# A change to a kernel

A Trainium2 kernel in raw Bass. Each change is traced through the code before it is run; then its result is given, and at the end why.

## The inputs

From the reference program:

~~~python
D_MODEL = 1024
BATCH = 1
SEQ = 256
DEPTH = 1
M_HEADS = 4
M_HEAD_DIM = D_MODEL // (2 * M_HEADS)
M_CHUNK = 64
CONV_W = 4
A_HEADS = 8
A_KV_GROUPS = 2
A_HPG = A_HEADS // A_KV_GROUPS
A_HEAD_DIM = D_MODEL // (2 * A_HEADS)
CMP_BLOCK = 32
CMP_STRIDE = 16
SEL_BLOCK = 64
SEL_TOP_N = 16
WINDOW = 512
Q_BLOCK = 128
FORCED_BONUS = 1e3
NUM_BUCKETS = 32
MAX_DISTANCE = 128
N_EXPERTS = 32
TOP_K = 4
D_EXPERT = D_MODEL
SWIGLU_LIMIT = 7.0
SWIGLU_ALPHA = 1.702
EXPERT_ROWS = 128
EPS = 1e-6
D_MIX = M_HEADS * M_HEAD_DIM + A_HEADS * A_HEAD_DIM
SPLIT_SIZES = (
    M_HEADS * M_HEAD_DIM,
    M_HEADS * M_HEAD_DIM,
    M_HEADS * M_HEAD_DIM,
    M_HEADS * M_HEAD_DIM,
    M_HEADS,
    M_HEADS,
    A_HEADS * A_HEAD_DIM,
    A_KV_GROUPS * A_HEAD_DIM,
    A_KV_GROUPS * A_HEAD_DIM,
    A_KV_GROUPS * A_HEAD_DIM,
    A_KV_GROUPS * A_HEAD_DIM,
    A_KV_GROUPS * A_HEAD_DIM,
    A_KV_GROUPS * A_HEAD_DIM,
    A_HEADS * 3,
)
D_IN = sum(SPLIT_SIZES)
DEPTH_2 = 2
def setup_inputs(seed=0):
    out = dict(first_inputs(seed))
    for name, value in second_inputs(seed + 1).items():
        if name != "x":
            out[name + "_2"] = value
    return out
def setup_inputs(seed=0):
    import zlib
    import numpy as np
    out = dict(_drawn_inputs(seed))
    spreads = {}
    factors = {'g_post_ffn': 3.16,
     'pos_cmp_k': 8.0,
     'b_router': 3.717,
     'b_up': 8.0,
     'b_down': 8.0,
     'q_norm_g_2': 8.0,
     'k_norm_g_2': 7.055,
     'lambda_q1_2': 3.279,
     'subln_g_2': 4.251,
     'b_rg_2': 8.0,
     'b_ig_2': 8.0,
     'rec_norm_g_2': 3.858,
     'norm_ffn_g_2': 3.72}
    for name, (base, spread) in spreads.items():
        noise = np.random.default_rng([zlib.crc32(name.encode()), seed]).standard_normal(out[name].shape)
        drawn = base * np.exp(spread * noise) if base else spread * noise
        out[name] = __import__('jax').numpy.asarray(drawn.astype(out[name].dtype))
    for name, factor in factors.items():
        out[name] = (out[name] * factor).astype(out[name].dtype)
    return out
~~~

## The kernel

This version passes the check below. Parts that the changes do not touch are left out, as marked.

~~~python
import math
from contextlib import ExitStack
import numpy as np
import concourse.bass as bass
from concourse import mybir
F32 = mybir.dt.float32
I32 = mybir.dt.int32
ALU = mybir.AluOpType
ACT = mybir.ActivationFunctionType
AX_X = mybir.AxisListType.X
P = 128
D = 1024
CHUNKS = D // P
S = 256
TT = S // P
META = 16
T2 = META + S
# ... lines 18 to 33 left out
ITEMS = E + S * TOPK // CAP
LIMIT, ALPHA = 7.0, 1.702
L2 = 2
H2, HD2 = 4, 64
ROPE = 16
REC = 512
FF = 2816
NF = FF // P
LRU_C = 8.0
LAM_INIT = [0.8 - 0.6 * math.exp(-0.3 * l) for l in range(L2)]
SLOTS, SLOT = 13, 2048
DOUBLE = 2 * SLOT
ANTE, ANTE_AT = 3, 12 * SLOT
# ... lines 47 to 53 stand in the diff
def const_at():
    at, out = 0, {}
# ... lines 56 to 61 left out
    half = BUCKETS // 2
# ... lines 63 to 67 left out
    at, width = const_at()
# ... lines 69 to 88 left out
    for tile, place in enumerate((META + rows, META + P + rows, np.where(rows % 32 < META, S + rows % 32, rows % 32 - META))):
# ... lines 90 to 107 left out
    out, at = {}, 0
# ... lines 109 to 116 left out
class Steps:
    def __init__(self, eng, sem, base=0):
        self.eng, self.sem, self.base, self.n = eng, sem, base, 0
    def __call__(self, ins):
        self.n += 1
        ins.then_inc(self.sem, 1)
        self.eng.wait_ge(self.sem, self.base + self.n)
# ... lines 124 to 131 left out
    out, at = {}, 0
    for kind, j in EARLY:
# ... lines 134 to 140 left out
EARLY_AT = early_places()
W_IN_COLS = [0, 256, 512, 768, C_KC, C_QA, C_QA + 256, C_KS, C_KW, 1024, 1280, 1536, 1792]
def filled_before(slot):
    return sum(1 for n, _ in EARLY_AT.values() if n % EARLY_SLOTS == slot)
# ... lines 145 to 158 left out
AGAIN = {
# ... lines 160 to 171 left out
    "tail_scored": ("decay_in", 4), "tail_max": ("decay_ready", 4), "tail_prob": ("decay_masked", 4),
    "tail_mixed": ("floor_ready", 1), "tail_turned": ("qk_made", 4), "tail_t": ("w_ready", 4), "o2_tail": ("num_made", 4),
# ... lines 174 to 181 stand in the diff
          w_cmp_k, w_cmp_v, pos_cmp_k, pos_cmp_v, rel_bias, w_out, w_router, b_router, w_up, b_up,
# ... lines 183 to 194 left out
    with ExitStack() as ctx:
        def sb(name, shape, dt=F32, stack=ctx):
            return stack.enter_context(nc.sbuf_tensor(name, shape, dt))
# ... lines 198 to 200 left out
        slot_in = [ctx.enter_context(nc.semaphore(f"slot_in{i}")) for i in range(SLOTS)]
        pb = [ctx.enter_context(nc.psum_tensor(f"bank{i}", [P, 512], F32)) for i in range(8)]
        mem = sb("ring_and_columns", [P, SLOTS * SLOT + 3 * CHUNKS * T2])
        ring = mem[:, 0:SLOTS * SLOT].rearrange("p (a n) -> p a n", n=SLOT)
# ... lines 205 to 213 left out
        C = {n: cst[:, a:a + w] for n, (a, w) in cat.items()}
        PC = sb("param_cols", [P, n_cols])
        xT = sb("xT", [P, CHUNKS, T2])
        ones = sb("ones", [P, P])
        eps = sb("eps", [P, 1])
        hT = column_tile(0)
        sq = column_tile(1)
        yT = column_tile(2)
        rstd = sb("rstd", [P, T2])
# ... lines 223 to 277 left out
        GA = b1("branch_gates", [P, TT, 24])
# ... lines 279 to 283 left out
        VM = b1("v_mlstm", [P, TT, MH * (MD + 1)])
# ... lines 285 to 295 left out
        ND = idle_s[:, 1632:1632 + 2 * MH]
# ... lines 297 to 319 left out
        RW = b2("router_work", [P, 8, TT, E])
# ... lines 321 to 358 left out
        def slab(slot, k, n):
            return ring[:, slot, 0:k * n].rearrange("p (k n) -> p k n", k=k)
# ... lines 361 to 366 left out
        def early_in(kind, j):
            at, _ = EARLY_AT[kind, j]
# ... lines 369 to 664 left out
            dve.tensor_reduce(quarters[:], C["ident"].rearrange("p (a n) -> p n a", n=32), AX_X, ALU.add)
# ... lines 666 to 839 left out
            dve.tensor_copy(GN[:], pb[2][0:CHUNKS, GAIN_AT:GAIN_AT + P]).then_inc(s["tail_gains"], 1)
# ... lines 841 to 864 left out
            dve.tensor_reduce(ST1[:, 4, :], ST1[:, 0:4, :].rearrange("p j t -> p t j"), AX_X, ALU.add).then_inc(s["y_var"], 1)
# ... lines 866 to 1325 left out
        def gpsimd_experts(pool):
# ... lines 1327 to 1338 left out
            with pool.Fori(0, E - 2) as n:
                before = pool.value_load(table[0:1, 2, bass.ds(n + 1, 1)], min_val=1, max_val=ITEMS)
                for j in range(EXPERT_DOUBLES):
                    copy_in(j, n * 32 + 32 + 16 * (j // ANTE + 1), before)
        def tensor_pass(pe, q):
            mm, tp, ident = pe.matmul, pe.transpose, C["ident"]
# ... lines 1345 to 1369 left out
            def up(i, e, halfway=None):
# ... lines 1371 to 1467 left out
        def vector_pass(dve, q, count):
            ts = dve.tensor_scalar
            place = lambda i: pass_place(dve, i)
# ... lines 1471 to 1477 left out
            with dve.Fori(0, count) as i:
# ... lines 1479 to 1487 left out
                dve.wait_ge(expert_used, EXPERT_SLABS * i + EXPERT_SLABS + 8)
# ... lines 1489 to 1505 left out
        QK = b3("qk2", [P, 8, T2])
# ... lines 1507 to 1519 left out
        FA = b3("ffn_act", [P, NF, T2])
        three.close()
        QT2, KT2 = QK[:, 0:4, :], QK[:, 4:8, :]
# ... lines 1523 to 1528 stand in the diff
        INNER = sq[:, 0:4, :]
        WORK = QK[:, 0:4, :]
        flat_sq, flat_y, flat_h = (v[:].rearrange("p k n -> p (k n)") for v in (sq, yT, hT))
        AT = flat_sq[:, 0:768].rearrange("p (b n) -> p b n", b=2)
        ATM = flat_sq[0:48, 768:1024].rearrange("p (b n) -> p b n", b=2)
        QN = flat_y[:, 0:2048].rearrange("p (j n) -> p j n", j=4)
# ... lines 1535 to 1548 left out
        MROWS = flat_y[:, 7 * T2:7 * T2 + 256].rearrange("p (k n) -> p k n", n=32)
        MSQ, MSUM = flat_y[:, 6 * T2:6 * T2 + P], flat_y[:, 6 * T2 + P:6 * T2 + P + META]
        RT = in_dead(128).rearrange("p (g d) -> p g d", g=8)
        TA = in_dead(5 * HD2).rearrange("p (j d) -> p j d", j=5)
# ... lines 1553 to 1563 stand in the diff
            old = AGAIN[name]
            return t2[name], (old[1] if old else 0) + n
        COLUMNS2 = [1536, 1792, 2048, 2304, 512, 768, 0, 256, 1024, 1280]
        SLAB_ORDER = ([4, 5, 6, 7, 0, 1, 2, 3, 8, 9], list(range(10)))
# ... lines 1568 to 1575 stand in the diff
                return 8, 256, w_out_2[l, :, 256 * (i - 10):256 * (i - 10) + 256]
            if i < 36:
                a = 256 * ((i - 14) // 2) + FF * ((i - 14) % 2)
# ... lines 1579 to 1586 stand in the diff
                return at("gt_made", 4 * l + 2 * (i - 2) + 2)
            if i < 8:
                return at("rows_made", 5 * l + 4)
            if i < 10:
# ... lines 1591 to 1630 stand in the diff
                        ins = mm(pb[3][32 * g:32 * g + 32, 0:256], MROWS[:, k, :], w[g][:, k, :], start=(k == 0), stop=(k == CHUNKS - 1),
                                 skip_group_check=True)
                return ins
            for n, b in enumerate(BANK_ORDER):
                pe.wait_ge(*at("m_sq", n + 1))
                ins = mm(pb[0][:, 0:S], ones[:], sq[:, 2 * b, 0:S], start=(n == 0), stop=(n == 3))
# ... lines 1637 to 1639 left out
            first_meta_rows(range(CHUNKS), [slab_in(0, i) for i in (6, 7, 4, 5)]).then_inc(t2["meta_made"], 1)
            for l in range(L2):
                n = NEEDED[l]
                def chunk(bank, w, m, src, columns, made=None):
                    for k in range(CHUNKS):
                        if made:
                            pe.wait_ge(*at(made, 8 * l + k + 1))
                        ins = mm(bank[:, 0:columns], w[:, k, P * m:P * m + P], src[:, k, 0:columns], start=(k == 0), stop=(k == CHUNKS - 1))
                    return ins
                def row_tile(bank, a, w, t, chunks=range(CHUNKS)):
# ... lines 1650 to 1657 stand in the diff
                    if c == 0:
# ... lines 1659 to 1665 stand in the diff
                for c in range(4):
                    w = slab_in(l, 2 + c // 2)
                    if c == 3:
                        pe.wait_ge(*at("n_root", l + 1))
                    chunk(pb[GATE_BANKS[c]], w, c % 2, yT, n).then_inc(t2["gt_made"], 1)
# ... lines 1671 to 1686 left out
                pe.wait_ge(t2["gate_w_in"], 64 * (l + 1))
# ... lines 1688 to 1703 left out
                if l:
                    w_v.append(slab_in(l, 9))
                    pe.wait_ge(*at("rows_free", row_place(l, 0) + 1))
                    for k in range(CHUNKS):
                        for g, w in enumerate((*w_v, *w_k)):
                            rows, first = (META, S) if g < 2 else (32, S - META)
                            ins = mm(pb[0][32 * g:32 * g + rows, 0:256], hT[:, k, first:T2], w[:, k, :], start=(k == 0), stop=(k == CHUNKS - 1),
                                     skip_group_check=True)
# ... lines 1712 to 1770 left out
                if l == 0:
                    for c, bank in enumerate((3, 6)):
                        r = slice(HD2 * c, HD2 * c + HD2)
                        for h in range(H2):
                            ins = mm(pb[bank][32 * h:32 * h + 32, 0:META], QT2[r, h, S - META:T2], KT2[r, h, S:T2], start=True, stop=True,
                                     skip_group_check=True)
# ... lines 1777 to 1834 left out
                for m in range(4, CHUNKS):
                    if m == 6:
                        w_o.append(slab_in(l, 13))
                    if m == 7:
                        pe.wait_ge(*at("out2_added", 8 * l + 1))
# ... lines 1840 to 1883 stand in the diff
                pool.dma_start(GQ[:, i, :, :], src.unsqueeze(0).broadcast_to([P, L2, HD2])).then_inc(t2["gains_in"], 16)
                pool.dma_start(GTL[HD2 * i:HD2 * i + HD2, :, :], src.unsqueeze(0).broadcast_to([HD2, L2, HD2])).then_inc(t2["gains_in"], 16)
            for l in range(L2):
                if l:
                    pool.wait_ge(*at("gates_made", 4 * l))
                for r, src in enumerate((w_rg_2, w_ig_2)):
                    for half in range(2):
                        pool.dma_start(WG[HD2 * half:HD2 * half + HD2, r, :, :],
# ... lines 1892 to 1897 stand in the diff
                return act.activation(dst, src, ACT.Sqrt, bias=eps[:], scale=scale)
            for n, b in enumerate(BANK_ORDER):
# ... lines 1900 to 1902 left out
            act.activation(rstd[:, T2 - 1:T2], eps[:], ACT.Sqrt)
            act.wait_ge(*at("m_summed", 1))
            root(rstd[:, 0:S], pb[0][:, 0:S], 1.0 / D).then_inc(t2["m_root"], 1)
            for k in range(CHUNKS):
                if k == 2:
                    act.wait_ge(*at("meta_made", 1))
                    act.activation(TNE, pb[3][:, 0:257], ACT.Copy).then_inc(t2["meta_copied"], 1)
                act.wait_ge(*at("m_x", k + 1))
                act.activation(yT[:, k, :], xT[:, k, :], ACT.Copy, scale=PC[:, r2["norm_mix_g_2"] + k:r2["norm_mix_g_2"] + k + 1]).then_inc(t2["n_u"], 1)
                act.activation(sq[:, k, :], xT[:, k, :], ACT.Square).then_inc(t2["n_sq"], 1)
            for l in range(L2):
# ... lines 1914 to 1922 left out
                def row_squares(j):
                    place = row_place(l, j)
# ... lines 1925 to 1928 left out
                    if place >= 2:
                        act.wait_ge(*at("rows_summed", place - 1))
                    bank = TN if l == 0 and j == 4 else row_bank(j)
                    act.activation(SQR[:, place % 2, 0:bank.shape[1]], bank, ACT.Square).then_inc(t2["rows_sq"], 1)
# ... lines 1933 to 2027 left out
                if l == 0:
                    act.wait_ge(*at("tail_turned", 1))
                    act.activation(ATT[:], pb[3][0:META, 256:384], ACT.Copy).then_inc(t2["tail_t"], 1)
# ... lines 2031 to 2045 left out
                for v in tiles:
                    ins = root(v, v, 1.0 / P) if v.shape[0] == P else act.activation(v, v, ACT.Sqrt, bias=eps[0:META, :], scale=1.0 / P)
                ins.then_inc(t2["o2_root"], 1)
                for k in range(CHUNKS):
                    act.wait_ge(*at("out2_added", 8 * l + k + 1))
                    act.activation(hT[:, k, 0:n], xT[:, k, 0:n], ACT.Copy, scale=PC[:, r2["norm_ffn_g_2"] + 8 * l + k:r2["norm_ffn_g_2"] + 8 * l + k + 1])\
# ... lines 2052 to 2077 stand in the diff
            dve.wait_ge(ante_copied, EXPERT_SLABS * E)
            mrows = xT[:, :, S:T2]
# ... lines 2080 to 2082 left out
            st(tt(sq[:, :, S:T2], mrows, mrows, ALU.mult))
            st(dve.tensor_reduce(MSUM, sq[:, :, S:T2].rearrange("p k r -> p r k"), AX_X, ALU.add))
            dve.tensor_copy(MSQ.rearrange("p (a r) -> p a r", r=META), MSUM.unsqueeze(1).broadcast_to([P, 8, META])).then_inc(t2["meta_in"], 1)
# ... lines 2086 to 2090 left out
            def add_part(k):
                dve.wait_ge(*at("m_part", k + 1))
                tt(xv[:, k, :], hv[:, k, :], xv[:, k, :], ALU.add).then_inc(t2["m_x"], 1)
            for k in range(CHUNKS):
                y = pb[4 + k // 2][:, S * (k % 2):S * (k % 2) + S]
                stt(hv[:, k, :], y, gt2[:, k:k + 1], rstd[:, 0:S], ALU.mult, ALU.mult).then_inc(t2["m_part"], 1)
# ... lines 2097 to 2101 left out
            ts(MEPS, TNE[:, 256:257], EPS / D, EPS * EPS, ALU.mult, ALU.add)
            def add_square(k, n, total):
                ins = tt(sq[:, 0, 0:n], sq[:, 0, 0:n], sq[:, k, 0:n], ALU.add)
                if k == CHUNKS - 1:
# ... lines 2106 to 2111 stand in the diff
                st(dve.memset(XR[:, :, 0:3], 0.0))
                dve.wait_ge(t2["gains_in"], 64)
                cos, sin = C["cos"].rearrange("p (t d) -> p t d", t=3), C["sin"].rearrange("p (t d) -> p t d", t=3)
                low, high = slice(0, ROPE // 2), slice(ROPE // 2, ROPE)
# ... lines 2116 to 2122 left out
                def row_sums(j):
                    place = row_place(l, j)
                    dve.wait_ge(*at("rows_sq", place + 1))
# ... lines 2126 to 2128 left out
                def row_rope(j):
                    place = row_place(l, j)
# ... lines 2131 to 2133 left out
                    dve.wait_ge(*at("rows_root", place + 1))
                    st(dve.reciprocal(SS[:, j, 0:g], SS[:, j, 0:g]))
                    tt(rows, bank, spread_last(SS[:, j, 0:g], HD2), ALU.mult).then_inc(t2["rows_free"], 1)
                    dve.wait_ge(*at("rows_free", place + 1))
# ... lines 2138 to 2252 left out
                dve.wait_ge(*at("o2_root", l + 1))
# ... lines 2254 to 2263 left out
                for t in tiles:
# ... lines 2265 to 2267 left out
                    ts(yT[:, 0:4, P * t:P * t + m], src, gains[:, l:l + 1], None, ALU.mult).then_inc(t2["att_ready"], 1)
                for m in range(CHUNKS):
                    dve.wait_ge(*at("out2_made", 8 * l + m + 1))
                    x = xT[:, m, 0:n]
                    tt(x, pb[OUT2_BANKS[m]][:, 0:n], x, ALU.add).then_inc(t2["out2_added"], 1)
                    dve.wait_ge(*at("out2_added", 8 * l + m + 1))
                    st(tt(sq[:, m, 0:n], x, x, ALU.mult))
                    if m:
                        add_square(m, n, "f_total")
                dve.wait_ge(*at("f_root", l + 1))
                st(dve.reciprocal(rstd[:, 0:n], rstd[:, 0:n]))
# ... lines 2279 to 2315 stand in the diff
            sync_block1(sp)
            sync_experts(sp)
            sync_block2(sp)
        @block.gpsimd
        def _(pool):
# ... lines 2321 to 2324 left out
        def _(act):
# ... lines 2326 to 2330 left out
        def _(dve):
# ... lines 2332 to 2335 left out
        def _(pe):
# ... lines 2337 to 2356 left out
    for i, (shape, dtype) in enumerate(_OUTS):
# ... lines 2358 to 2363 left out
~~~

## The check

Each version is built for the chip and then run in the instruction-level simulator with its race detector on. The run must end, and the outputs must be finite and agree with the reference within bounds. A version can fail by a data race, a semaphore race, a deadlock, NaN or inf, wrong values, a read of memory that it has not written, or a refusal by the build. The simulator fills memory that was never written with NaN and refuses most reads of bytes that still belong to an earlier tile.

## Change 1, to the kernel above

~~~diff
--- before.py
+++ after.py
@@ -47,7 +47,12 @@
 EXPERT_DOUBLES = 6
 EARLY_SLOTS = 8
 EXPERT_SLABS = 12
-LAYER_SLABS = 52
+FAST_UNITS = 10
+DOWN_UNITS = CHUNKS // 2
+STEPS = 7
+LAYER_STEPS = STEPS * (FAST_UNITS + DOWN_UNITS)
+LAYER_SUMS = 4 * (FAST_UNITS + DOWN_UNITS)
+LAYER_COPIES, LAYER_HALVES = 4 * FAST_UNITS, 3 * FAST_UNITS
 VECTOR_STEPS = 46
 CONST_COLS = dict(ident=128, flip=128, causal=128, before=128, pick=512, iota=GROUPS * CAP, column=OVER, rev=384, room=480,
                   mask=416, mask_tail=META, cos=3 * HD2, sin=3 * ROPE, pair=2, number=1, four=E)
@@ -174,8 +179,9 @@
     "o2_root": ("ym_ready", 4), "o2_rows": ("cmp_scored", 1), "o2_turned": ("cmp_logit", 1), "att_ready": ("cmp_exp", 1),
     "out2_made": ("cmp_prob", 1), "out2_added": ("cmp_turned", 1), "f_summed": ("ya_ready", 4),
     "f_root": ("y_made", 4), "f_h": ("yg_turned", 4), "gu_made": ("yg_made", 5), "g_sig": ("y_root", 2),
-    "gu_out": ("x1_cols", 4), "down_made": ("y_var", 1), "down_added": ("n2_var", 1), "n_u": ("bias_rows_in", 32), "f_u": ("consts_in", 32), "m_part": ("tail_gains", 2), "g_scaled": ("sides_made", 3), "gate_w_in": None, "gains_in": None,
-    "x_out": ("x1_turned", 4), "rows_out": ("n2_summed", 1), "stored": ("xr_in", 16), "steps2": None, "steps2_a": None,
+    "gu_out": ("x1_cols", 4), "token_sums": ("y_var", 1), "down_added": ("n2_var", 1),
+    "unit_step": None, "unit_copied": None, "half_added": None, "weight_sums": None, "n_u": ("bias_rows_in", 32), "f_u": ("consts_in", 32), "m_part": ("tail_gains", 2), "g_scaled": ("sides_made", 3), "gate_w_in": None, "gains_in": None,
+    "x_out": ("x1_turned", 4), "rows_out": ("n2_summed", 1), "stored": ("xr_in", 16), "rows_too": ("y_var", 21), "steps2": None, "steps2_a": None,
     "n_total": ("routed", 1), "f_total": ("cmp_pt", 1),
 }
 def build(nc, x, c, w_ada, b_ada, g_pre_mix, g_post_mix, g_pre_ffn, g_post_ffn, w_in, b_gates, conv_qk,
@@ -1523,6 +1529,7 @@
         FS = PB[:].rearrange("p a c n -> p (a c n)")[:, 0:4 * T2].rearrange("p (k n) -> p k n", k=4)
         flat_fa = FA[:].rearrange("p k n -> p (k n)")
         XR = flat_fa[:, 0:4 * (T2 + 3)].rearrange("p (k n) -> p k n", k=4)
+        GV, SV = FS[:, 0:2, :], FS[:, 2:4, :]
         FSv = flat_fa[:, 0:4 * T2].rearrange("p (k n) -> p k n", k=4)
         part = lambda i: flat_fa[:, 1100 + 4 * T2 * i:1100 + 4 * T2 * (i + 1)].rearrange("p (k n) -> p k n", k=4)
         XC, GT, RG, IG = (part(i) for i in range(4))
@@ -1553,11 +1560,14 @@
         TB = in_dead(5 * ROPE).rearrange("p (j d) -> p j d", j=5)
         GTL = in_dead(L2 * HD2).rearrange("p (l d) -> p l d", l=L2)
         GQ = wr[:].rearrange("p k e -> p (k e)")[:, 0:2 * L2 * HD2].rearrange("p (a l d) -> p a l d", a=2, l=L2)
-        outb = QK[:].rearrange("p k n -> p (k n)")[:, 0:TT * D].rearrange("p (t d) -> p t d", t=TT)
+        outb = flat_y[:, 0:TT * D].rearrange("p (t d) -> p t d", t=TT)
         OUT2_BANKS = (6, 0, 4, 5, 1, 7, 2, 6)
         GATE_BANKS = (5, 6, 7, 4)
         BANK_ORDER = (0, 2, 1, 3)
-        DOWN_BANKS = ((4, 5, 6, 7, 0, 1, 5, 6), (4, 5, 6, 7, 0, 1, 2, 3))
+        UP_SETS = ((0, 1, 2), (4, 5, 6))
+        DOWN_SETS = (((4, 5, 6), (0, 1, 2), (3, 7, 0), (4, 5, 6)), ((4, 5, 6), (0, 1, 2), (4, 5, 6), (0, 1, 2)))
+        LAST_ROWS = (3, 7)
+        CHUNK_ORDER = (tuple(range(CHUNKS)), (0, 4, 1, 5, 2, 6, 3, 7))
         NEEDED = (T2, S)
         t2 = {n: (s[v[0]] if v else ctx.enter_context(nc.semaphore(n))) for n, v in AGAIN.items()}
         def at(name, n):
@@ -1568,8 +1578,7 @@
         ROW_PLACE = ((1, 2, 3, 4, 0), (0, 1, 2, 3, 4))
         def row_place(l, j):
             return 5 * l + ROW_PLACE[l][j]
-        def layer_slab(l, at):
-            i = SLAB_ORDER[l][at] if at < 10 else at
+        def layer_slab(l, i):
             if i < 10:
                 return 8, 256, w_in_2[l, :, COLUMNS2[i]:COLUMNS2[i] + 256]
             if i < 14:
@@ -1579,8 +1588,20 @@
                 return 8, 256, w_gu_2[l, :, a:a + 256]
             m, half = (i - 36) // 2, (i - 36) % 2
             return 11, P, w_down_2[l, 11 * P * half:11 * P * half + 11 * P, P * m:P * m + P]
-        def slab_done(l, at_):
-            i = SLAB_ORDER[l][at_] if at_ < 10 else at_
+        def layer_entries(l):
+            out = [("load", i) for i in SLAB_ORDER[l] + list(range(10, 16))]
+            for j in range(1, FAST_UNITS + 1):
+                out += [("load", 14 + 2 * j), ("load", 15 + 2 * j), ("sum", 14 + 2 * j, 0), ("sum", 14 + 2 * j, 1)]
+            for m in range(DOWN_UNITS):
+                out += [("load", 36 + 2 * (m + 4)), ("load", 37 + 2 * (m + 4)), ("load", 36 + 2 * m), ("load", 37 + 2 * m)]
+                out += [("sum", 36 + 2 * m, v) for v in range(3)]
+            return out
+        RING2 = [(l, *entry) for l in range(L2) for entry in layer_entries(l)]
+        RING2_AT = {entry: n for n, entry in enumerate(RING2)}
+        def unit_steps(l, unit, step=STEPS):
+            return LAYER_STEPS * l + STEPS * unit + step
+        def entry_done(n):
+            l, _, i = RING2[n][:3]
             if i < 2:
                 return at("xr_made", 4 * l + 2 * i + 2)
             if i < 4:
@@ -1591,40 +1612,71 @@
                 return at("v_made", 3 * l + 3)
             if i < 14:
                 return at("out2_made", 8 * l + 2 * (i - 10) + 2)
+            if i < 16:
+                return at("gu_made", l + 1)
             if i < 36:
-                return at("gu_made", 11 * l + (i - 14) // 2 + 1)
-            return at("down_made", 8 * l + (i - 36) // 2 + 1)
+                return at("unit_step", unit_steps(l, (i - 14) // 2 - 1))
+            return at("unit_step", unit_steps(l, FAST_UNITS + (i - 36) // 2 % DOWN_UNITS))
+        def load_arrived(l, i):
+            n = RING2_AT[l, "load", i]
+            slot = n % SLOTS
+            before = filled_before(slot) + (1 if slot < EXPERT_SLABS and slot % 2 == 0 else 0)
+            return slot_in[slot], 16 * (before + sum(1 for m in range(slot, n + 1, SLOTS) if RING2[m][1] == "load"))
+        def load_slab(l, i):
+            slot = RING2_AT[l, "load", i] % SLOTS
+            return slab(slot, 8, 256) if i < 36 else slab(slot, 11, P)
+        def sum_slot(l, i, v):
+            return ring[:, RING2_AT[l, "sum", i, v] % SLOTS, :]
+        def up_parts(l, j):
+            i = 14 + 2 * j
+            g, u = load_slab(l, i), load_slab(l, i + 1)
+            first, second = sum_slot(l, i, 0), sum_slot(l, i, 1)
+            part = lambda v, q: v[:, 1024 * q:1024 * q + 1024].rearrange("p (k n) -> p k n", k=4)
+            return (g[:, 0:4, :], g[:, 4:8, :], u[:, 0:4, :], u[:, 4:8, :]), (part(first, 0), part(first, 1), u[:, 0:4, :], part(second, 0))
+        def down_parts(l, m):
+            low, high = 36 + 2 * m, 36 + 2 * (m + 4)
+            quarters2 = tuple(load_slab(l, i) for i in (low, low + 1, high, high + 1))
+            part = lambda v: sum_slot(l, low, v)[:, 0:11 * P].rearrange("p (k n) -> p k n", k=11)
+            return quarters2, (part(0), part(1), quarters2[2], part(2))
+        def token_halves(tile, n):
+            return tile[:, :, 0:n // 2], tile[:, :, n // 2:n]
+        def up_tokens(n):
+            h = n // 2
+            t_sums = flat_sq[:, 0:16 * h].rearrange("p (v k n) -> p v k n", v=4, k=4)
+            return [t_sums[:, v] for v in range(4)]
+        def down_tokens(n):
+            h = n // 2
+            spread_out = lambda tile: tile[:, 0:11 * h].rearrange("p (k n) -> p k n", k=11)
+            return [spread_out(QK[:].rearrange("p k n -> p (k n)")), spread_out(flat_h), FA[:, 0:11, h:n], spread_out(flat_sq[:, 2 * T2:8 * T2])]
         def o_rows(l, t):
             return 3 * l + t + 1
         def sync_block2(sp):
             last = EXPERT_SLABS * passes(sp)
-            for n in range(L2 * LAYER_SLABS):
-                l, i = n // LAYER_SLABS, n % LAYER_SLABS
+            for n, (l, kind, i, *_) in enumerate(RING2):
+                if kind != "load":
+                    continue
                 if n >= SLOTS:
-                    sp.wait_ge(*slab_done((n - SLOTS) // LAYER_SLABS, (n - SLOTS) % LAYER_SLABS))
+                    sp.wait_ge(*entry_done(n - SLOTS))
                 elif n < EXPERT_SLABS:
                     sp.wait_ge(expert_used, last + (n + 1))
                 else:
                     sp.wait_ge(ante_copied, EXPERT_SLABS * E)
                 k, w, src = layer_slab(l, i)
                 sp.dma_start(slab(n % SLOTS, k, w), src.rearrange("(k p) n -> p k n", p=P)).then_inc(slot_in[n % SLOTS], 16)
-            rows_of = out[0].rearrange("(t p) d -> p t d", p=P)
-            for half in range(2):
-                sp.wait_ge(*at("rows_out", 2 * half + 2))
-                a = slice(512 * half, 512 * half + 512)
-                sp.dma_start(rows_of[:, :, a], outb[:, :, a]).then_inc(t2["stored"], 16)
-            sp.wait_ge(*at("stored", 32))
+            for pair in range(2):
+                for t in range(TT):
+                    sp.wait_ge(*at(("rows_out", "rows_too")[t], pair + 1))
+                    cols = lambda v: v.rearrange("p (q n) -> p q n", q=2)[:, :, 256 * pair:256 * pair + 256]
+                    sp.dma_start(cols(out[0, P * t:P * t + P, :]), cols(outb[:, t, :])).then_inc(t2["stored"], 16)
+            sp.wait_ge(*at("stored", 64))
         def tensor_block2(pe):
             mm, tp, ident = pe.matmul, pe.transpose, C["ident"]
             def over_partitions(bank, n, sem, count, done):
                 pe.wait_ge(*at(sem, count))
                 mm(pb[bank][:, 0:n], ones[:], sq[:, 0, 0:n], start=True, stop=True).then_inc(t2[done], 1)
             def slab_in(l, i):
-                place = SLAB_ORDER[l].index(i) if i < 10 else i
-                slot = place % SLOTS
-                before = filled_before(slot) + (1 if slot < EXPERT_SLABS and slot % 2 == 0 else 0)
-                pe.wait_ge(slot_in[slot], 16 * (before + 4 * l + place // SLOTS + 1))
-                return slab(slot, 8, 256) if i < 36 else slab(slot, 11, P)
+                pe.wait_ge(*load_arrived(l, i))
+                return load_slab(l, i)
             def first_meta_rows(chunks, w):
                 for k in chunks:
                     for g in range(4):
@@ -1650,8 +1702,9 @@
                     for k in chunks:
                         ins = mm(pb[bank][:, a:a + 256], hT[:, k, P * t:P * t + P], w[:, k, :], start=(k == 0), stop=(k == CHUNKS - 1))
                     return ins
+                chunk_at = CHUNK_ORDER[l]
                 if l:
-                    pe.wait_ge(*at("down_added", 6))
+                    pe.wait_ge(*at("down_added", STEPS * (DOWN_UNITS - 1)))
                 w_x = [slab_in(l, 0), slab_in(l, 1)]
                 order = [(k, c) for k in range(2) for c in range(3)] + [(k, 3) for k in range(2)] + [(k, c) for k in range(2, CHUNKS) for c in range(4)]
                 for k, c in order:
@@ -1659,7 +1712,7 @@
                         pe.wait_ge(*at("n_u", 8 * l + k + 1))
                     if l == 0 and k == 0 and c == 3:
                         pe.wait_ge(*at("meta_copied", 1))
-                    ins = mm(pb[c][:, 0:T2], w_x[c // 2][:, k, P * (c % 2):P * (c % 2) + P], yT[:, k, :], start=(k == 0), stop=(k == CHUNKS - 1))
+                    ins = mm(pb[c][:, 0:T2], w_x[c // 2][:, chunk_at[k], P * (c % 2):P * (c % 2) + P], yT[:, chunk_at[k], :], start=(k == 0), stop=(k == CHUNKS - 1))
                     if k == CHUNKS - 1:
                         ins.then_inc(t2["xr_made"], 1)
                 over_partitions(4, T2, "n_total", l + 1, "n_summed")
@@ -1840,44 +1893,118 @@
                     if m > 4:
                         rec_half(m, w_o[m // 2])
                     att_half(m, w_o[m // 2])
-                for j in range(NF // 2):
-                    if j == 1:
-                        pe.wait_ge(*at("f_h", 8 * l + 8))
+                pe.wait_ge(*at("out2_added", 8 * l + 2))
+                for r in range(2):
+                    w = slab_in(l, 14 + r)
+                    for m in range(2):
+                        if r + m == 2:
+                            pe.wait_ge(*at("f_root", l + 1))
+                        ins = chunk(pb[2 * r + m], w, m, hT, n, "f_u" if r + m == 0 else None)
+                        if r + m == 0:
+                            over_partitions(3, n, "f_total", l + 1, "f_summed")
+                ins.then_inc(t2["gu_made"], 1)
+                h = n // 2
+                def product(bank, w, moving, ms, first=True, last=True):
+                    K = w.shape[1]
+                    for m in ms:
+                        for k in range(K):
+                            ins = mm(pb[bank][:, h * m:h * m + h], w[:, k, P * m:P * m + P], moving[:, k, :], start=(first and m == 0 and k == 0),
+                                     stop=(last and m == ms[-1] and k == K - 1), skip_group_check=True)
+                    ins.then_inc(t2["unit_step"], 1)
+                def weight_sum(unit, v):
+                    pe.wait_ge(*at("weight_sums", LAYER_SUMS * l + 4 * unit + v))
+                def token_sum(v):
+                    pe.wait_ge(*at("token_sums", 10 * l + v))
+                pe.wait_ge(*at("f_h", 8 * l + 8))
+                low, high = token_halves(yT, n)
+                t1, t2_, t3, t4 = up_tokens(n)
+                for j in range(1, FAST_UNITS + 1):
+                    a, b, c = UP_SETS[j % 2]
+                    unit = j - 1
+                    copied, added = LAYER_COPIES * l + 4 * unit, LAYER_HALVES * l + 3 * unit
                     if j >= 2:
                         pe.wait_ge(*at("gu_out", 11 * l + j - 1))
-                    if j == 0:
-                        pe.wait_ge(*at("out2_added", 8 * l + 2))
-                    for r in range(2):
-                        w = slab_in(l, 14 + 2 * j + r)
-                        for m in range(2):
-                            if j == 0 and r + m == 2:
-                                pe.wait_ge(*at("f_root", l + 1))
-                            ins = chunk(pb[4 * (j % 2) + 2 * r + m], w, m, yT if j else hT, n, "f_u" if j + r + m == 0 else None)
-                            if j + r + m == 0:
-                                over_partitions(3, n, "f_total", l + 1, "f_summed")
-                    ins.then_inc(t2["gu_made"], 1)
-                def final_rows(half):
-                    pe.wait_ge(*at("down_added", 8 * l + 4 * half + 4))
+                    slab_in(l, 14 + 2 * j)
+                    slab_in(l, 15 + 2 * j)
+                    (w11, w12, w21, w22), (s1, s2, s3, s4) = up_parts(l, j)
+                    product(a, w11, low[:, 0:4], (0, 1), last=False)
+                    weight_sum(unit, 1)
+                    if j == 1:
+                        token_sum(1)
+                    product(c, s1, t1, (0, 1), last=False)
+                    product(b, w12, low[:, 4:8], (0, 1))
+                    weight_sum(unit, 2)
+                    if j == 1:
+                        token_sum(2)
+                    pe.wait_ge(*at("unit_copied", copied + 1))
+                    product(a, s2, t2_, (0, 1), first=False, last=False)
+                    weight_sum(unit, 3)
+                    pe.wait_ge(*at("unit_copied", copied + 2))
+                    product(c, s4, high[:, 4:8], (0, 1), first=False)
+                    if j == 1:
+                        token_sum(4)
+                    pe.wait_ge(*at("half_added", added + 1))
+                    product(b, w22, t4, (0, 1))
+                    weight_sum(unit, 4)
+                    pe.wait_ge(*at("unit_copied", copied + 3))
+                    product(a, s3, t3, (0, 1), first=False)
+                def last_rows(i, chunks):
                     for t in range(TT):
-                        for i in range(4):
-                            ins = tp(pb[4 + 2 * half + t][:, P * i:P * i + P], xT[:, 4 * half + i, P * t:P * t + P], ident)
-                        ins.then_inc(t2["x_out"], 1)
-                pe.wait_ge(*at("gu_out", 11 * l + 10))
-                for m in range(CHUNKS):
-                    if l == 0 and m >= 6:
-                        pe.wait_ge(*at("down_added", m - 4))
-                    for half in range(2):
-                        w = slab_in(l, 36 + 2 * m + half)
-                        for k in range(11):
-                            kk = 11 * half + k
-                            if m == 0 and kk == NF - 2:
-                                pe.wait_ge(*at("gu_out", 11 * l + 11))
-                            ins = mm(pb[DOWN_BANKS[l][m]][:, 0:n], w[:, k, :], FA[:, kk, 0:n], start=(kk == 0), stop=(kk == NF - 1))
-                    ins.then_inc(t2["down_made"], 1)
-                    if l == 1 and m == 5:
-                        final_rows(0)
+                        for half in chunks:
+                            ins = tp(pb[LAST_ROWS[t]][:, P * (2 * half + i % 2):P * (2 * half + i % 2) + P], xT[:, 4 * half + i, P * t:P * t + P], ident)
+                        if i % 2 and 1 in chunks:
+                            ins.then_inc(t2["x_out"], 1)
+                low, high = token_halves(FA, n)
+                t1, t2_, t3, t4 = down_tokens(n)
+                for i in range(DOWN_UNITS):
+                    a, b, c = DOWN_SETS[l][i]
+                    unit = FAST_UNITS + i
+                    added = STEPS * (DOWN_UNITS * l + i)
+                    if i == 0:
+                        pe.wait_ge(*at("gu_out", 11 * l + 10))
+                    elif i == 1:
+                        pe.wait_ge(*at("gu_out", 11 * l + 11))
+                    else:
+                        pe.wait_ge(*at("down_added", STEPS * (DOWN_UNITS * l + i - 1)))
+                    for part in (36 + 2 * i, 37 + 2 * i, 44 + 2 * i, 45 + 2 * i):
+                        slab_in(l, part)
+                    (w11, w12, w21, w22), (s1, s2, s3, s4) = down_parts(l, i)
+                    product(a, w11, low[:, 0:11], (0,), last=False)
+                    weight_sum(unit, 1)
+                    if i == 0:
+                        token_sum(5)
+                    if l == 0 and i == 2:
+                        pe.wait_ge(*at("down_added", STEPS * i))
+                    product(c, s1, t1, (0,), last=False)
+                    if i == 0:
+                        pe.wait_ge(*at("gu_out", 11 * l + 11))
+                    product(b, w12, low[:, 11:22], (0,))
+                    if l == 1 and i:
+                        pe.wait_ge(*at("down_added", STEPS * (DOWN_UNITS * l + i)))
+                        if i == 3:
+                            pe.wait_ge(*at("rows_out", 1))
+                            pe.wait_ge(*at("rows_too", 1))
+                        last_rows(i - 1, (0, 1))
+                    weight_sum(unit, 2)
+                    if i == 0:
+                        token_sum(8)
+                    pe.wait_ge(*at("down_added", added + 1))
+                    product(a, s2, t2_, (0,), first=False, last=False)
+                    weight_sum(unit, 3)
+                    pe.wait_ge(*at("down_added", added + 2))
+                    product(c, s4, high[:, 11:22], (0,), first=False)
+                    if i == 0:
+                        token_sum(10)
+                    pe.wait_ge(*at("down_added", added + 3))
+                    product(b, w22, t4, (0,))
+                    weight_sum(unit, 4)
+                    pe.wait_ge(*at("down_added", added + 4))
+                    product(a, s3, t3, (0,), first=False)
                 if l == 1:
-                    final_rows(1)
+                    pe.wait_ge(*at("down_added", STEPS * (2 * DOWN_UNITS - 1) + 5))
+                    last_rows(3, (0,))
+                    pe.wait_ge(*at("down_added", STEPS * 2 * DOWN_UNITS))
+                    last_rows(3, (1,))
         def gpsimd_block2(pool):
             pool.wait_ge(*at("m_y", 3))
             for i, src in enumerate((q_norm_g_2, k_norm_g_2)):
@@ -1892,6 +2019,25 @@
                                        src[l].rearrange("(a two) d e -> two d a e", two=2)[half]).then_inc(t2["gate_w_in"], 16)
             pool.wait_ge(t2["gains_in"], 64)
             pool.wait_ge(t2["gate_w_in"], 64 * L2)
+            add = Steps(pool, t2["weight_sums"])
+            for l in range(L2):
+                pool.wait_ge(*at("o2_root", l + 1))
+                for unit in range(FAST_UNITS + DOWN_UNITS):
+                    j, i = unit + 1, unit - FAST_UNITS
+                    up = unit < FAST_UNITS
+                    (w11, w12, w21, w22), (s1, s2, s3, s4) = up_parts(l, j) if up else down_parts(l, i)
+                    loads = (14 + 2 * j, 15 + 2 * j) if up else (44 + 2 * i, 45 + 2 * i, 36 + 2 * i, 37 + 2 * i)
+                    for load in loads:
+                        pool.wait_ge(*load_arrived(l, load))
+                    first = RING2_AT[l, "sum", 14 + 2 * j if up else 36 + 2 * i, 0]
+                    pool.wait_ge(*entry_done(first - SLOTS))
+                    if not up:
+                        pool.wait_ge(*entry_done(first + 1 - SLOTS))
+                    add(pool.tensor_tensor(s1, w21, w22, ALU.add))
+                    add(pool.tensor_tensor(s2, s1, w11, ALU.subtract))
+                    pool.wait_ge(*entry_done(first + (1 if up else 2) - SLOTS))
+                    add(pool.tensor_tensor(s4, w12, s2, ALU.subtract))
+                    add(pool.tensor_tensor(s3, w11, w21, ALU.subtract))
         def scalar_block2(act):
             st = Steps(act, t2["steps2_a"])
             def root(dst, src, scale):
@@ -2052,26 +2198,34 @@
                        .then_inc(t2["f_u"], 1)
                 act.wait_ge(*at("f_summed", l + 1))
                 root(rstd[:, 0:n], pb[3][:, 0:n], 1.0 / D).then_inc(t2["f_root"], 1)
-                for j in range(NF // 2):
-                    if j:
-                        act.wait_ge(*at("gu_made", 11 * l + j + 1))
-                    else:
-                        act.wait_ge(*at("g_scaled", l + 1))
-                    if j >= 2:
-                        act.wait_ge(*at("gu_out", 11 * l + j - 1))
-                    for m in range(2):
-                        gate = pb[4 * (j % 2) + m][:, 0:n] if j else sq[:, m, 0:n]
-                        ins = act.activation(FS[:, 2 * (j % 2) + m, 0:n], gate, ACT.Sigmoid)
-                    ins.then_inc(t2["g_sig"], 1)
+                act.wait_ge(*at("g_scaled", l + 1))
+                act.activation(SV[:, :, 0:n], GV[:, :, 0:n], ACT.Sigmoid).then_inc(t2["g_sig"], 1)
+                h = n // 2
+                for j in range(1, FAST_UNITS + 1):
+                    a, b, c = (pb[i][:, 0:n].rearrange("p (m r) -> p m r", m=2) for i in UP_SETS[j % 2])
+                    step = lambda v: act.wait_ge(*at("unit_step", unit_steps(l, j - 1, v)))
+                    gate, value = GV, FA[:, 2 * j:2 * j + 2, :]
+                    act.wait_ge(*(at("half_added", LAYER_HALVES * l + 3 * (j - 1)) if j > 1 else at("gu_out", 11 * l + 1)))
+                    step(1)
+                    act.activation(gate[:, :, 0:h], a, ACT.Copy).then_inc(t2["unit_copied"], 1)
+                    step(2)
+                    act.activation(value[:, :, h:n], c, ACT.Copy).then_inc(t2["unit_copied"], 1)
+                    step(4)
+                    act.activation(gate[:, :, h:n], a, ACT.Copy).then_inc(t2["unit_copied"], 1)
+                    act.wait_ge(*at("half_added", LAYER_HALVES * l + 3 * (j - 1) + 2))
+                    act.wait_ge(*at("gu_out", 11 * l + j))
+                    act.activation(SV[:, :, 0:n], GV[:, :, 0:n], ACT.Sigmoid).then_inc(t2["g_sig"], 1)
+                    step(6)
+                    act.activation(value[:, :, 0:h], b, ACT.Copy).then_inc(t2["unit_copied"], 1)
                 if l + 1 < L2:
-                    for k in range(CHUNKS):
-                        act.wait_ge(*at("down_added", 8 * l + k + 1))
+                    for place, k in enumerate(CHUNK_ORDER[l + 1]):
+                        act.wait_ge(*at("down_added", STEPS * (place // 2) + (7 if place % 2 else 5)))
                         gain = r2["norm_mix_g_2"] + 8 * (l + 1) + k
                         act.activation(yT[:, k, :], xT[:, k, :], ACT.Copy, scale=PC[:, gain:gain + 1]).then_inc(t2["n_u"], 1)
-            for b in range(4):
-                act.wait_ge(*at("x_out", b + 1))
-                half, t = b // 2, b % 2
-                act.activation(outb[:, t, 512 * half:512 * half + 512], pb[4 + b][:], ACT.Copy).then_inc(t2["rows_out"], 1)
+            for pair in range(2):
+                act.wait_ge(*at("x_out", TT * pair + 1))
+                cols = outb[:, 0, :].rearrange("p (q n) -> p q n", q=2)[:, :, 256 * pair:256 * pair + 256]
+                act.activation(cols, pb[LAST_ROWS[0]][:].rearrange("p (q n) -> p q n", q=2), ACT.Copy).then_inc(t2["rows_out"], 1)
         def vector_block2(dve):
             tt, ts, stt = dve.tensor_tensor, dve.tensor_scalar, dve.scalar_tensor_tensor
             st = Steps(dve, t2["steps2"])
@@ -2106,6 +2260,10 @@
                     ins.then_inc(t2[total], 1)
                 else:
                     st(ins)
+            def rows_copy(pair):
+                dve.wait_ge(*at("x_out", TT * pair + 2))
+                cols = outb[:, 1, :].rearrange("p (q n) -> p q n", q=2)[:, :, 256 * pair:256 * pair + 256]
+                dve.tensor_copy(cols, pb[LAST_ROWS[1]][:].rearrange("p (q n) -> p q n", q=2)).then_inc(t2["rows_too"], 1)
             for l in range(L2):
                 n = NEEDED[l]
                 col = lambda name, k: PC[:, r2[name] + k:r2[name] + k + 1]
@@ -2279,37 +2437,95 @@
                 for k in range(CHUNKS):
                     ins = stt(yT[:, k, 0:n], xT[:, k, 0:n], col("norm_ffn_g_2", 8 * l + k), rstd[:, 0:n], ALU.mult, ALU.mult)
                     ins.then_inc(t2["f_h"], 1)
-                dve.wait_ge(*at("gu_made", 11 * l + 1))
+                h = n // 2
+                token = Steps(dve, t2["token_sums"], AGAIN["token_sums"][1] + 10 * l)
+                def token_part(out, x, y):
+                    token(tt(out, x, y, ALU.subtract))
+                low, high = token_halves(yT, n)
+                t1, t2_, t3, t4 = up_tokens(n)
+                dve.wait_ge(*at("f_h", 8 * l + 8))
+                token_part(t1, high[:, 0:4], low[:, 0:4])
+                token_part(t2_, high[:, 4:8], t1)
+                token_part(t3, high[:, 4:8], high[:, 0:4])
+                token_part(t4, low[:, 4:8], t2_)
+                dve.wait_ge(*at("gu_made", l + 1))
                 for m in range(2):
-                    ins = tt(sq[:, m, 0:n], pb[m][:, 0:n], rstd[:, 0:n], ALU.mult)
+                    ins = tt(GV[:, m, 0:n], pb[m][:, 0:n], rstd[:, 0:n], ALU.mult)
                 ins.then_inc(t2["g_scaled"], 1)
                 for m in range(2):
-                    tt(FA[:, m, 0:n], pb[2 + m][:, 0:n], rstd[:, 0:n], ALU.mult)
+                    ins = tt(FA[:, m, 0:n], pb[2 + m][:, 0:n], rstd[:, 0:n], ALU.mult)
+                st(ins)
                 dve.wait_ge(*at("g_sig", 11 * l + 1))
-                for m in range(2):
-                    ins = tt(FS[:, m, 0:n], sq[:, m, 0:n], FS[:, m, 0:n], ALU.mult)
-                st(ins)
-                for m in range(2):
-                    ins = tt(FA[:, m, 0:n], FA[:, m, 0:n], FS[:, m, 0:n], ALU.mult)
-                ins.then_inc(t2["gu_out"], 1)
-                for j in range(1, NF // 2):
+                st(tt(SV[:, :, 0:n], GV[:, :, 0:n], SV[:, :, 0:n], ALU.mult))
+                tt(FA[:, 0:2, 0:n], FA[:, 0:2, 0:n], SV[:, :, 0:n], ALU.mult).then_inc(t2["gu_out"], 1)
+                act_low, act_high = token_halves(FA, n)
+                d1, d2, d3, d4 = down_tokens(n)
+                for j in range(1, FAST_UNITS + 1):
+                    a, b, c = (pb[i][:, 0:n].rearrange("p (m r) -> p m r", m=2) for i in UP_SETS[j % 2])
+                    step = lambda v: dve.wait_ge(*at("unit_step", unit_steps(l, j - 1, v)))
+                    copied = lambda v: dve.wait_ge(*at("unit_copied", LAYER_COPIES * l + 4 * (j - 1) + v))
+                    step(3)
+                    copied(1)
+                    tt(GV[:, :, 0:h], b, GV[:, :, 0:h], ALU.add).then_inc(t2["half_added"], 1)
+                    step(5)
+                    copied(3)
+                    tt(GV[:, :, h:n], c, GV[:, :, h:n], ALU.add).then_inc(t2["half_added"], 1)
                     dve.wait_ge(*at("g_sig", 11 * l + j + 1))
-                    for m in range(2):
-                        gs = FS[:, 2 * (j % 2) + m, 0:n]
-                        ins = tt(gs, pb[4 * (j % 2) + m][:, 0:n], gs, ALU.mult)
-                    st(ins)
-                    for m in range(2):
-                        ins = tt(FA[:, 2 * j + m, 0:n], pb[4 * (j % 2) + 2 + m][:, 0:n], FS[:, 2 * (j % 2) + m, 0:n], ALU.mult)
-                    ins.then_inc(t2["gu_out"], 1)
-                for m in range(CHUNKS):
-                    dve.wait_ge(*at("down_made", 8 * l + m + 1))
-                    x = xT[:, m, 0:n]
-                    tt(x, pb[DOWN_BANKS[l][m]][:, 0:n], x, ALU.add).then_inc(t2["down_added"], 1)
+                    tt(SV[:, :, 0:n], GV[:, :, 0:n], SV[:, :, 0:n], ALU.mult).then_inc(t2["half_added"], 1)
+                    if j == 6:
+                        dve.wait_ge(*at("gu_out", 11 * l + 6))
+                        token_part(d1, act_high[:, 0:11], act_low[:, 0:11])
+                    step(7)
+                    copied(4)
+                    value = FA[:, 2 * j:2 * j + 2, 0:n]
+                    halves = value.rearrange("p m (q r) -> p m q r", q=2)
+                    st(tt(halves, a.unsqueeze(2).broadcast_to([P, 2, 2, h]), halves, ALU.add))
+                    dve.wait_ge(*at("half_added", LAYER_HALVES * l + 3 * j))
+                    tt(value, value, SV[:, :, 0:n], ALU.mult).then_inc(t2["gu_out"], 1)
+                    if j == 9:
+                        dve.wait_ge(*at("gu_out", 11 * l + 10))
+                        token_part(d2[:, 0:9], act_high[:, 11:20], d1[:, 0:9])
+                        token_part(d3[:, 0:9], act_high[:, 11:20], act_high[:, 0:9])
+                dve.wait_ge(*at("gu_out", 11 * l + 11))
+                token_part(d2[:, 9:11], act_high[:, 20:22], d1[:, 9:11])
+                token_part(d3[:, 9:11], act_high[:, 20:22], act_high[:, 9:11])
+                token_part(d4, act_low[:, 11:22], d2)
+                for i in range(DOWN_UNITS):
+                    a, b, c = (pb[q][:, 0:h] for q in DOWN_SETS[l][i])
+                    first, second = xT[:, i, 0:n], xT[:, i + 4, 0:n]
+                    done = STEPS * (DOWN_UNITS * l + i)
+                    def add_step(v, x, bank, after=0):
+                        dve.wait_ge(*at("unit_step", unit_steps(l, FAST_UNITS + i, v)))
+                        if after:
+                            dve.wait_ge(*at("down_added", done + after))
+                        tt(x, bank, x, ALU.add).then_inc(t2["down_added"], 1)
+                    def chunk_square(k, v):
+                        dve.wait_ge(*at("down_added", done + v))
+                        x = xT[:, k, :]
+                        if k == 0:
+                            st(tt(sq[:, 0, :], x, x, ALU.mult))
+                            return
+                        st(tt(sq[:, 1, :], x, x, ALU.mult))
+                        ins = tt(sq[:, 0, :], sq[:, 0, :], sq[:, 1, :], ALU.add)
+                        if k == CHUNKS - 1:
+                            ins.then_inc(t2["n_total"], 1)
+                        else:
+                            st(ins)
+                    add_step(1, first[:, 0:h], a)
+                    add_step(2, second[:, h:n], c)
+                    add_step(3, first[:, 0:h], b, 1)
+                    add_step(4, first[:, h:n], a)
+                    add_step(5, first[:, h:n], c, 4)
                     if l == 0:
-                        dve.wait_ge(*at("down_added", m + 1))
-                        st(tt(sq[:, m, :], x, x, ALU.mult))
-                        if m:
-                            add_square(m, T2, "n_total")
+                        chunk_square(i, 5)
+                    if l == 1 and i == 2:
+                        rows_copy(0)
+                    add_step(6, second[:, 0:h], b)
+                    both = second.rearrange("p (q r) -> p q r", q=2)
+                    add_step(7, both, a.unsqueeze(1).broadcast_to([P, 2, h]), 6)
+                    if l == 0:
+                        chunk_square(i + 4, 7)
+            rows_copy(1)
         block = ctx.enter_context(nc.Block())
         @block.sync
         def _(sp):
~~~

### Trace

1. Hunks in order.
- Constants: `LAYER_SLABS` goes. Seven steps per unit, 10 up units and 4 down units per layer.
- `AGAIN`: `down_made` goes. `token_sums` sits on `y_var` from 1 and `rows_too` on `y_var` from 21. Four fresh semaphores appear.
- `GV`, `SV` name halves of `FS`; `outb` moves from `QK` to `flat_y`; bank sets and `CHUNK_ORDER` are new.
- Ring: `RING2` mixes DMA loads and computed sums over 13 slots.
- Sync: loads follow `RING2`; four output DMAs.
- PE: seven-product units; final transposes go to banks 3 and 7.
- Pool: weight sums. ACT and DVE: copies, adds, token sums, row copies.

2. Is the algebra right? With w11, w12 from the gate and w21, w22 from up, Pool makes S1=w21+w22, S2=S1-w11, S4=w12-S2, S3=w11-w21. DVE makes T1=B12-B11, T2=B22-T1, T3=B22-B12, and `t4` = B21-T2, the negated Winograd T4. Bank a: P1, then +P6, then +P7. Bank c: P5, then +P3. Bank b: P2, later restarted with the negated P4. Gate low = P1+P2, gate high = P1+P6+P5+P3, value low = -P4+U3, value high = P5+U3. All four are Winograd's outputs. The down adds give the same four, with `both` receiving U3.

3. PSUM flags. `start=(first and m == 0 and k == 0)`: at n=272, h=136, m=0 writes columns 0:136 and clears the bank's bits; m=1 writes 136:272 with bits clear, so it overwrites. Per the Trainium skill's PSUM page, `first_mm` clears the whole bank and a later flagless matmul overwrites where the bit is clear. Later `first=False` passes find all bits set and add; a synchronised mid-group read is allowed there. The value holds.

4. Up unit orderings. PE steps: 1 a, 2 c, 3 b, 4 a, 5 c, 6 b, 7 a. ACT copies after steps 1, 2, 4, 6; DVE reads after 3, 5, 7. Step 4 waits `unit_copied` +1 (a read), step 5 +2 (c read), step 6 `half_added` +1 (b read), step 7 +3 (a read). ACT and DVE never share a bank at once: DVE's a read waits copied(4), ACT's last. Unit j=1 uses 4,5,6 after `f_h`, hence after all out2 adds. j=2 uses 0,1,2 and waits `gu_out` 1, which comes after the last read of j=0's banks. j=10 waits `gu_out` 9, which covers j=8 on the same set. Closed.

5. Is `GV` overwritten early? ACT at j=2 waits `half_added` 3, the `SV` product that last reads `GV`. The sigmoid waits +2 and `gu_out` j, so the old `SV` is read out. j=1 waits `gu_out` 1. `g_sig` totals 1+10=11 per layer, matching `11 * l + j + 1`.

6. Counts. `token_sums`: 4 up, d1 is 5, two at j=9 (6, 7), then 8, 9, 10. PE waits 5 for d1, 8 for complete d2, 10 for d4; d3, finished at 9, is used after that. Two layers make 20, so 1+20=21 starts `rows_too`. `unit_step`: 7*14=98=`LAYER_STEPS`. `weight_sums`: 4*14=56 in order s1, s2, s4, s3, the order PE waits. `down_added`: 28 per layer; 56 is the final wait.

7. Token buffers. Up sums fill `flat_sq[0:16h]` = 2176 at h=136, exactly `sq`. The f-total read of `sq[:, 0]` ended before `f_root`, which precedes `f_h`. d1 (1496 columns) lies in `QK`, d2 in `flat_h`, d4 in `sq` from 544 with 1496 columns. d3 overwrites `FA[:, 0:11, h:n]`; is that quarter still needed? d1 read it at j=6, after `gu_out` 6 (chunks 0..11), and no product uses B12. d3[9:11] reads its own place exactly. d4 is written after `gu_out` 11, so PE no longer reads the up sums. `chunk_square` touches columns below 544 only.

8. Ring capacity: could the waits form a cycle? A layer has 16+40+28=84 entries. Entry n waits for n-13's unit, whose entries end at most six later, at n-7. So no up or down unit waits for a load behind the one blocked. Down unit at B: B+6 waits for B-7, the preceding unit. Pool waits likewise before writing, including `first + 2` for s4. First sum: n=18, slot 5, occupant n=5, which is slab 1, freed by `xr_made`. Layer 1's n=84 waits entry 71, in down unit 2. No cycle appears.

9. Arrival counts. `load_arrived` counts only loads of a slot on top of the unchanged base; sums raise nothing on `slot_in`. A slot's next load follows the occupant unit's step 7, hence `weight_sums` 4, hence Pool's own arrival wait. One DMA per slot semaphore is in flight.

10. In-place s3: up writes `u[:, 0:4]` (w21) after s1 has completed through `Steps`; PE reads only `u[:, 4:8]` directly. Down uses the high first slab likewise. Down slabs take 1408 of 2048. Pool touches SBUF only. The GPSIMD page warns that consecutive instructions are no barrier; each add waits its own semaphore, which closes it.

11. Down banks. Layer 0: unit 0 on 4,5,6 waits `gu_out` 10 (j=9 had them); unit 1 on 0,1,2 waits 11; unit 2 on 3,7,0 waits 14 before bank 0; unit 3 on 4,5,6 waits 14. Within a unit, steps 4 to 7 wait adds 1 to 4. Layer 1's first products on 0..3 wait 21, so unit 2 is drained; bank 4 comes after `n_total`, after unit 3's last add. That total is released at k=7, last in 0,4,1,5,2,6,3,7. ACT fills `yT` in that order and PE reads `chunk_at[k]` after the matching `n_u`.

12. Final rows. Layer 1's down sets leave 3 and 7 free. Units 1, 2, 3 transpose chunk pairs 0, 1, 2, each after full adds; `x_out` rises twice at i=1 and twice at the last call, total 4. Does DVE block PE? At unit 2 `rows_copy(0)` stands after step 5's add; PE issues `last_rows(1)` after step 3, waiting only on unit 1's adds. At unit 3 PE waits both copies before reusing the banks. Columns: 256*half+128*(i%2) in the bank goes to 512*half+256*pair+128*(i%2), as `cols` states. `outb` overwrites `yT` after unit 10's products. `stored` reaches 64.

13. Operands. Each DVE add has at most one PSUM input; all operands start at partition 0, clear of the quadrant hazard. `a.unsqueeze(2).broadcast_to([P, 2, 2, h])` has three free dims; the Trainium skill's scalar-operand page names three 3-D patterns for `s3s3d3_tt`, which suits it if partitions are apart. `low`/`high` for rope are reassigned inside each layer. Left-out lines could still name `down_made` or `LAYER_SLABS`; none printed does.

14. Weighing: no printed line yields a race, cycle or wrong count. The riskiest new access is Pool's write of sums into ring slots, closed by `pool.wait_ge(*entry_done(first - SLOTS))` and its companions; next is d3 over `FA`, closed by d1's earlier completed step. The remaining doubt is unseen lines and the 4-D operand. The forecast is a pass.

Verdict before the run: it passes the check (chance of passing: 80 in 100).

### Result

The version passed the check. It also gave the right result on a Trainium2 chip.

## Why change 1 passed

A near version failed with a data race:

~~~text
RaceCondition: Single-core race (core 0)
READ(xT) without proper synchronization with prior op WRITE(xT) which is DVE instruction #1382, but this READ is only synchronized with DVE instructions through #1381.
Prior Instruction I-3907 : DVE TensorTensor wait:S[n2_var]>=54 out=[dt.float32@xT_set+944:[[2176, 128], [1, 128]]] in=[dt.float32@bank2_set:[[512, 128], [1, 128]], dt.float32@xT_set+944:[[2176, 128], [1, 128]]] op=AluOpType.add  update:S[n2_var]++1
[cut]
~~~

From that version to this one:

~~~diff
--- before.py
+++ after.py
@@ -2002,4 +2002,5 @@
                     product(a, s3, t3, (0,), first=False)
                 if l == 1:
+                    pe.wait_ge(*at("down_added", STEPS * (2 * DOWN_UNITS - 1) + 5))
                     last_rows(3, (0,))
                     pe.wait_ge(*at("down_added", STEPS * 2 * DOWN_UNITS))
~~~

The final output transposes could most easily have broken. In layer 1's unit 3, `first` is `xT` chunk 3. Its low half is finished by add 3, and its high half is finished by `add_step(5, first[:, h:n], c, 4)`. Before its last product, PE waits on `down_added` only for `added + 4`. The wait for `STEPS * 2 * DOWN_UNITS` = 56 stands after `last_rows(3, (0,))`, the transposes that read chunk 3. What orders them is `pe.wait_ge(*at("down_added", STEPS * (2 * DOWN_UNITS - 1) + 5))`, which is 7*7+5 = 54 adds. With the base of 1 from `("n2_var", 1)`, that is a wait for 55.

The near version lacks that line. The message's write lies at offset 944 = 3*272+128 and reads bank 2, the `c` of `DOWN_SETS[1][3]`. It waits for `n2_var` 54, which is 1+49+4, so it is add 5. The unsynchronised read is known through #1381, one instruction short. The message as shown does not print the reader; by the code it is the t=1 transpose of chunk 3, since t=0 reads the low half.

The rule comes from code and message: PE must be synchronized with the DVE write whose bytes it reads, here by a wait that covers the increment of add 5. No chip run of the near version is shown.

The trace in hindsight. The forecast was right. Step 12 came closest to deciding it, but it follows pairs 0, 1 and 2 only. It never checks `last_rows(3, (0,))` against the wait for 54 adds; step 6 names only the later 56.

Step 9 is false where it says "A slot's next load follows the occupant unit's step 7". That holds only for unit entries. Load 13 in slot 0 follows slab 4's `rows_made`, and slabs 14 and 15 are released by `gu_made`. Step 8's "B+6 waits for B-7, the preceding unit" fails for the first down unit of a layer: in layer 0, B is 56 there, and entry 49 belongs to the up unit j=9, two units earlier. The wait is only easier to meet, so no cycle follows.

The other recounts hold: 84 entries per layer, 7*14 = 98 steps, and 20 token sums. The pass, with the build and the chip run, settles the doubts in step 13 about the three-free-dimension operand and left-out uses of `down_made` or `LAYER_SLABS`.

To carry over. When a result is finished by several partial adds, count the semaphore value after the last add that touches each region, and check that every final reader on another engine waits for that value rather than for the value that merely freed a bank.
